# A change to a kernel

A Trainium2 kernel in raw Bass. Each change is traced through the code before it is run; then its result is given, and at the end why.

## The inputs

From the reference program:

~~~python
D_MODEL = 1024
BATCH = 1
SEQ = 512
DEPTH = 1
DEC_BATCH = 1
DEC_SEQ = 1024
PAST_LEN = 128
D_RNN = 1280
N_LRU_BLOCKS = 8
LRU_BLOCK = D_RNN // N_LRU_BLOCKS
LRU_C = 8.0
LRU_CONV_W = 4
LRU_CONV_PAD = (2, 1)
HEAD_DIM = 128
N_HEADS = D_MODEL // HEAD_DIM
N_KV_HEADS = 2
GROUP = N_HEADS // N_KV_HEADS
WINDOW = 128
BLOCK = 128
N_BUCKETS = 32
MAX_DISTANCE = 128
Q_DIM = N_HEADS * HEAD_DIM
KV_DIM = N_KV_HEADS * HEAD_DIM
D_FF = 3 * D_MODEL
FFN_CONV_W = 3
FFN_CONV_PAD = (1, 1)
ALPHA = (2.0 * DEPTH) ** 0.25
BETA = (8.0 * DEPTH) ** -0.25
LN_EPS = 1e-5
NEG_INF = -1e30
SPLIT_SIZES = (D_RNN, D_RNN, Q_DIM, KV_DIM, KV_DIM, D_MODEL, D_MODEL)
SPLIT_IDX = tuple(sum(SPLIT_SIZES[:i + 1]) for i in range(len(SPLIT_SIZES) - 1))
D_IN = sum(SPLIT_SIZES)
V_OFF = 2 * D_RNN + Q_DIM + KV_DIM
kernel_name = "hybrid_rglru_swa_encoder"
~~~

The reference program's inputs, by name, type and shape:

~~~text
x_prompt: float32 [1, 512, 1024]
x_sample: float32 [1, 1024, 1024]
rel_table: float32 [32, 8]
w_in: float32 [1, 1024, 6144]
b_in: float32 [1, 6144]
w_lru_conv: float32 [1, 4, 1280]
b_lru_conv: float32 [1, 1280]
w_rg_a: float32 [1, 2, 8, 160, 160]
b_rg_a: float32 [1, 2, 8, 160]
w_rg_x: float32 [1, 2, 8, 160, 160]
b_rg_x: float32 [1, 2, 8, 160]
lru_lambda: float32 [1, 2, 1280]
w_lru_out: float32 [1, 1280, 1024]
attn_sink: float32 [1, 8]
w_attn_out: float32 [1, 1024, 1024]
w_o: float32 [1, 1024, 1024]
b_o: float32 [1, 1024]
ln1_g: float32 [1, 1024]
ln1_b: float32 [1, 1024]
w_up: float32 [1, 1024, 6144]
b_up: float32 [1, 6144]
w_ffn_conv: float32 [1, 3, 6144]
b_ffn_conv: float32 [1, 6144]
w_down: float32 [1, 3072, 1024]
b_down: float32 [1, 1024]
ln2_g: float32 [1, 1024]
ln2_b: float32 [1, 1024]
~~~

## The kernel

This version passes the check below. Parts that the changes do not touch are left out, as marked.

~~~python
import math
from contextlib import ExitStack, contextmanager
import numpy as np
import concourse.bass as bass
from concourse import mybir
F32 = mybir.dt.float32
F32R = mybir.dt.float32r
ALU = mybir.AluOpType
ACT = mybir.ActivationFunctionType
P = 128
D_MODEL = 1024
KD = D_MODEL // P
D_RNN = 1280
BLOCKS = 8
BLOCK_CH = D_RNN // BLOCKS
REST = BLOCK_CH - P
HALF = P // REST
RT = BLOCKS + BLOCKS // HALF
# ... lines 19 to 25 left out
CH = 512
# ... lines 27 to 34 left out
SEQS = (1024, 512)
NAMES = ("x_sample", "x_prompt")
TMAX = max(SEQS)
# ... lines 38 to 54 left out
QKV_GROUP = ((0, 1, 2, 3, 1, 0), (0, 1, 0, 1, 0, 1))
# ... lines 56 to 69 left out
def first_slab(q, phase):
    return q * SLABS_SEQ + FIRST[phase]
# ... lines 72 to 93 left out
def build(nc, A, out):
    ctx = ExitStack()
    with ctx:
# ... lines 97 to 105 left out
        def part(start):
# ... lines 107 to 136 left out
        X = [wide, narrow]
# ... lines 138 to 144 left out
        tau = [[place(f"tau{n}{i}", [P, TMAX]) for i in range(2)] for n in range(2)]
# ... lines 146 to 178 left out
        YR = [[place(f"YR{n}", [P, RT - BLOCKS, TMAX], F32R) for n in "HL"], narrow_yr]
# ... lines 180 to 194 left out
        HL = place("HL", [P, FG, TMAX], F32R)
# ... lines 196 to 221 left out
        part(at_w)
        x_tok = [place(f"x_tok{i}", [P, SLAB])[:, 0:D_MODEL] for i in range(4)]
        part(at_gs)
        x1 = [place(f"x1{i}", [P, CH]) for i in range(2)]
        ps = ctx.enter_context(nc.psum_tensor("ps", [P, 8, CH], F32))
        def scratch(name, shape, dtype=F32):
            return nc.dram_tensor(name, shape, dtype).ap()
        w_split = scratch("w_split", (SLABS_SEQ, P, 2, SLAB))
        gs_dram = scratch("gs_dram", (BLOCKS, 96, GATEW))
# ... lines 231 to 238 stand in the diff
        def sem(name):
            return ctx.enter_context(nc.semaphore(name))
        class PerSeq:
            every = []
            def __init__(self, name):
                self.sem = sem(name)
                PerSeq.every.append(self.sem)
            def __getitem__(self, q):
                return self.sem
        def of_each(name):
            return [sem(f"{name}_{q}") for q in range(len(SEQS))]
# ... lines 250 to 258 left out
        slab_done = sem("slab_done")
# ... lines 260 to 277 left out
        gate_evac = of_each("gate_evac")
# ... lines 279 to 281 left out
        rest_moved = of_each("rest_moved")
# ... lines 283 to 287 left out
        scan_done = of_each("scan_done")
        y_ready = of_each("y_ready")
        y_stored = of_each("y_stored")
# ... lines 291 to 304 left out
        pt_split = PerSeq("pt_split")
        attn_full = PerSeq("attn_full")
# ... lines 307 to 312 stand in the diff
        gate_loaded = [PerSeq(f"gate_loaded{i}") for i in range(2)]
        z_stored = [PerSeq(f"z_stored{i}") for i in range(2)]
# ... lines 315 to 345 left out
        class Order:
            def __init__(self, eng, s):
                self.eng, self.sem, self.count, self.turns = eng, s, 0, 0
            def __call__(self, ins):
                self.count += 1
                ins.then_inc(self.sem, 1)
                self.eng.wait_ge(self.sem, self.turns + self.count)
# ... lines 353 to 361 left out
        def end_phase(eng, number, wait=True):
            eng.drain().then_inc(phase_end, 1)
            if wait:
                eng.wait_ge(phase_end, 3 * number)
# ... lines 366 to 376 left out
        REST_TILE = HALF
# ... lines 378 to 386 left out
        slab_at = {e: i for i, e in enumerate(order_lru)}
# ... lines 388 to 393 left out
        def group_free(eng, q, p):
            if p >= (2 + AHEAD if q else 2):
                last = proj_order[p - 2]
                if last[0] == "u":
                    eng.wait_ge(raw_read[q], channel_at[last[1:]] + 1)
                else:
                    eng.wait_ge(proj_evac[q], gelu_at[last] + 1)
        def feature_tile(h, jj):
            return BLOCKS + h if jj == REST_TILE else HALF * h + jj
        def behind_gates(h, jj):
            at = slab_at[("gates", h, jj)] + 1
            out = []
            while at < len(order_lru) and order_lru[at][0] != "gates":
# ... lines 407 to 409 left out
        phases = ["lru", "attn", "mlp"]
        def out_row(q, tt):
            last = SEQS[q] // P - 1
            if tt in (0, last):
                return raw[0][:, 0:D_MODEL]
            return raw[1][:, 0:D_MODEL] if tt == last - 1 else acc[:, tt - 1, :]
        def out_sem(q, tt):
# ... lines 417 to 422 stand in the diff
            return 4 if is_short(T) else 2
        def gate_bank(i, T):
            return 4 + i % 4 if is_short(T) else 4 + 2 * (i % 2)
        def stack_rests(eng, q, T, h, jj):
            eng.wait_ge(u_split[q], channel_at[(h, REST_TILE)] + 1)
            rows = slice(REST * jj, REST * (jj + 1))
            for n, src in enumerate((ur_head, ur_tail, ur_head)):
                eng.dma_start(u_stack[REST * n:REST * (n + 1), 0:T].bitcast(F32), src[rows, 0:T].bitcast(F32)).then_inc(stack_moved[q], 16)
        def move_rest_gates(eng, q, T, h, jj):
            eng.wait_ge(gate_evac[q], 5 * (HALF * h + jj + 1) + gate_banks(T))
            for m in range(4):
                eng.dma_start(sigr[m][REST * jj:REST * (jj + 1), 0:T],
                              sig_rest[REST * m:REST * (m + 1), 0:T]).then_inc(rest_moved[q], 16)
        def square(d, T):
            if is_short(T):
                return sq[:, d * T:(d + 1) * T]
            return (sq, sig_rest)[d][:, 0:T]
# ... lines 440 to 447 stand in the diff
                def load(s, slot, src, width=D_MODEL):
                    sp.wait_ge(split_done, s + 1)
                    sp.dma_start(raw[slot][:, 0:width], src).then_inc(raw_in[slot], 16)
                def save(s, slot, width=D_MODEL):
                    sp.wait_ge(split_done, s + 3)
                    sp.dma_start(w_split[s, :, :, 0:width], slabs[0][slot][:, :, 0:width].bitcast(F32)).then_inc(
                        w_saved[slot] if slot < 5 else wo_saved, 16)
# ... lines 455 to 479 stand in the diff
                        save(n - 2, n % 2, width_of[n - 2])
# ... lines 481 to 486 stand in the diff
                        stack_rests(sp, 0, T, 1, 0)
                blk = BLOCKS - 1
                def two_at_a_time(phase, array, width, width_ahead, between=lambda: None):
                    s0 = first_slab(0, phase)
                    for k in range(2):
                        load(s0 + k, k, array[k, :, :], width)
                        save(s0 + k - 2, k, width_ahead)
                        if phase == "attn" and order_lru[s0 + k - 2][0] == "gates":
                            sp.dma_start(gs_dram[blk, :, :], gs[:, :].bitcast(F32)).then_inc(gs_saved, 16)
                    between()
                    with sp.Fori(0, SLABS[phase] // 2 - 1) as i:
                        for k in range(2):
# ... lines 499 to 513 stand in the diff
                s0 = first_slab(0, "w_o")
                for n in range(KD):
                    load(s0 + n, n % 2, A["w_out"][n, :, :])
                    save(s0 + n - 2, slot_of(0, "w_o", n - 2) if n >= 2 else n)
                s0 = first_slab(0, "mlp")
# ... lines 519 to 521 left out
                with sp.Fori(0, NG - 1) as i:
# ... lines 523 to 527 left out
                for slot in range(5):
                    sp.wait_ge(w_saved[slot], 16 * TOTAL[0][slot])
                sp.wait_ge(wo_saved, 16 * 6)
                sp.wait_ge(gs_saved, 16 * BLOCKS)
                T = SEQS[1]
                mlp_end = first_slab(0, "mlp") + 12 * (NG - 1) + 3
                last_gates = None
                for n, (kind, h, jj) in enumerate(order_lru):
                    s = first_slab(1, "lru") + n
                    if n < 4:
                        if n == 3:
                            sp.wait_ge(x_split, 2 * KD)
# ... lines 540 to 542 left out
                    fetch(free, n, slot_of(1, "lru", n), width_of[n])
                    if kind == "gates":
                        blk = HALF * h + jj
                        if blk:
# ... lines 547 to 552 stand in the diff
                            store_y(sp, 1, T, h, jj - 2)
                    if (kind, h, jj) == ("g", 1, 0):
                        stack_rests(sp, 1, T, 1, 0)
                for phase, width in (("attn", D_MODEL), ("y_lru", SLAB), ("y_attn", D_MODEL)):
                    for n in range(SLABS[phase]):
                        free = first_slab(1, phase) + n - 4 + 3
# ... lines 559 to 561 left out
                        if (phase, n) in WITH:
                            k = WITH.index((phase, n))
                            sp.wait_ge(phase_end, 3 * end_of(1, "attn"))
                            fetch(free, FIRST["w_o"] + k, slot_of(1, "w_o", k))
                fetch(first_slab(1, "mlp") - SLABS["w_o"] - 4 + 3, FIRST["w_o"] + 6, slot_of(1, "w_o", 6))
                fetch(first_slab(1, "w_o") + 2, FIRST["w_o"] + 7, slot_of(1, "w_o", 7))
                s0 = first_slab(1, "mlp")
                for n in range(12):
                    if n == 1:
                        sp.wait_ge(res_taken[1], T // P - 2)
                    if n == 2:
                        sp.wait_ge(res_taken[1], T // P)
# ... lines 574 to 580 left out
            def _(pool):
                order = Order(pool, pool_step)
                pool.sem_inc(split_done, 2)
                def split(s, slot, landed, width, saves):
                    pool.wait_ge(raw_in[slot], landed)
                    pool.wait_ge(slab_done, s + 1)
# ... lines 587 to 601 left out
                if True:
                    q, T = 0, SEQS[0]
                    s0 = first_slab(q, "lru")
                    gate = 0
# ... lines 606 to 622 left out
                    for k in range(KD):
                        pool.wait_ge(raw_in[k % 2], landed(s0, k // 2, 0))
                        if k < 2:
                            pool.wait_ge(slab_done, first_slab(q, "y_lru") + SLABS["y_lru"] + 2)
                        elif k < 6:
                            pool.wait_ge(slab_done, s0 + 2)
# ... lines 629 to 632 left out
                        pool.tensor_tensor(tail, raw[k % 2][:, 0:D_MODEL], head.bitcast(F32), ALU.subtract).then_inc(split_done, 1)
                        pool.wait_ge(split_done, s0 + k + 3)
                    s0 = first_slab(q, "mlp")
                    def split_mlp(s, n, landed, free, saves):
                        slot = SLOT[n]
                        pool.wait_ge(raw_in[n % 2], landed)
                        pool.wait_ge(slab_done, free)
# ... lines 640 to 643 left out
                        pool.tensor_tensor(half(0, slot, 1)[:, 0:D_MODEL], raw[n % 2][:, 0:D_MODEL],
                                           half(0, slot, 0)[:, 0:D_MODEL].bitcast(F32), ALU.subtract).then_inc(split_done, 1)
# ... lines 646 to 661 left out
                for k in range(KD):
                    x_q, head, tail = (z[:, k, 0:T] for z in (x_in[q], *X[q]))
                    pool.wait_ge(x_head_done, KD * q + k + 1)
                    pool.tensor_tensor(tail, x_q, head.bitcast(F32), ALU.subtract).then_inc(x_split, 1)
# ... lines 666 to 671 left out
            def _(pe):
                pe.sem_inc(slab_done, 2)
# ... lines 674 to 685 left out
                def slab_in(q, phase, n, g=0):
                    if q == 0:
                        pe.wait_ge(split_done, first_slab(q, phase) + 12 * g + n + 3)
# ... lines 689 to 694 left out
                def project(group, T, phase, n, nk=KD, rhs=x_rhs, ready=None, g=0):
                    slab_in(q, phase, n, g)
                    product(group, T, nk, slab_lhs(slot_of(q, phase, n)), rhs, ready).then_inc(slab_done, 1)
                for q, T in enumerate(SEQS):
# ... lines 699 to 703 left out
                    def gates(h, jj):
# ... lines 705 to 707 left out
                        if q:
                            pe.wait_ge(stack_in, 16 * (BLOCKS + blk + 1))
# ... lines 710 to 713 left out
                        for m in range(5):
                            first = gate_bank(5 * blk + m, T)
                            pe.wait_ge(gate_evac[q], 5 * blk + m + 1)
# ... lines 717 to 725 left out
                            last.then_inc(gate_full[q] if m < 4 else slab_done, 1)
# ... lines 727 to 736 left out
                    for m in range(EARLY):
                        if m < 2:
                            group_free(pe, q, 20 + m)
                        else:
                            pe.wait_ge(gate_evac[q], 41 if m == 2 else 40 + gate_banks(T) - 1 if is_short(T) else 42)
                        project(m, T, "attn", m)
                    end_phase(pe, end_of(q, "lru"), wait=False)
# ... lines 744 to 749 left out
                    for kv in range(KV):
# ... lines 751 to 791 left out
                        def mixture_gates(n, side):
# ... lines 793 to 806 left out
                            if per_block == 2 or side == 1:
                                last.then_inc(slab_done, 1)
# ... lines 809 to 849 left out
                    s0 = first_slab(q, "y_lru")
                    def y_rhs(t, kk, c):
                        if kk < BLOCKS:
# ... lines 853 to 860 stand in the diff
                        slab_in(q, "y_lru", m)
                        y_product(m, range(BLOCKS))
                    for m in range(2):
                        y_product(m, range(BLOCKS, RT)).then_inc(slab_done, 1)
                    for m in range(2, KD):
                        pe.wait_ge(prod_taken[q], m + 1)
                        slab_in(q, "y_lru", m)
                        y_product(m, range(RT)).then_inc(slab_done, 1)
                    pe.wait_ge(at_in[q], 32 * (KD // 2))
                    for m in range(KD):
                        pe.wait_ge(prod_taken[q], KD + m + 1)
                        project(m % 2, T, "y_attn", m, KD, lambda t, kk, c: AT[q][t][:, kk, c * CH:(c + 1) * CH])
                    s0 = first_slab(q, "w_o")
                    nt = T // P
                    TH = T // 2
# ... lines 876 to 902 left out
                    for tt in range(nt // 2, nt):
# ... lines 904 to 908 left out
                        for k in range(KD):
                            last = mixed_out(tt, k)
                            if tt == nt - 1:
                                last.then_inc(slab_done, 1)
# ... lines 913 to 925 left out
                    def up_half(n, side):
                        at = side * TH
                        dst = ps[:, 2 * n + at // CH, at % CH:at % CH + TH]
# ... lines 929 to 941 left out
                    def down_part(g, tt, kk):
                        pair = (tt + 2) % 4
                        pe.wait_ge(h_split[q], FG * g + kk + 1)
# ... lines 945 to 951 left out
                    def down(g, first):
                        for kk in range(FG):
                            for tt in range(first):
# ... lines 955 to 960 left out
                                if tt == nt - 1:
                                    last.then_inc(slab_done, 1)
                                elif kk == FG - 1:
                                    last.then_inc(down_full[q], 1)
                        for tt in range(first, nt):
# ... lines 966 to 969 left out
                            for kk in range(FG):
                                last = down_part(g, tt, kk)
                                if tt == nt - 1:
                                    last.then_inc(slab_done, 1)
# ... lines 974 to 979 left out
                    up_half(0, 1).then_inc(slab_done, 1)
                    up_half(1, 1).then_inc(slab_done, 1)
# ... lines 982 to 1001 left out
            def _(act):
                order = Order(act, act_step)
                A1 = nc.scalar.activation
# ... lines 1005 to 1009 left out
                def load_x(q, first=0, end=KD // 2):
                    for i in range(first, end):
                        act.dma_start(x_in[q][:, 2 * i:2 * i + 2, 0:SEQS[q]],
                                      A[f"xT{q}"][2 * i:2 * i + 2, :, :].rearrange("k p t -> p k t")).then_inc(x_landed[i], 16)
                def head_of_x(q, k):
                    act.wait_ge(x_landed[k // 2], 16 * (q + 1))
                    A1(X[q][0][:, k, 0:SEQS[q]], x_in[q][:, k, 0:SEQS[q]], ACT.Copy).then_inc(x_head_done, 1)
                load_x(0, 0, 2)
                act.dma_start(cols[:, :], A["cols"]).then_inc(cols_in, 16)
                load_x(0, 2)
                act.dma_start(onehot[:, :], A["onehot"]).then_inc(consts_in, 16)
# ... lines 1021 to 1027 stand in the diff
                            head_of_x(0, k)
                        act.wait_ge(cols_in, 16)
                        act.wait_ge(consts_ready, 2)
                        A1(lam_t[1], lam_t[0], ACT.Exp, scale=-1.0).then_inc(exp_lam, 1)
                    def make_constants():
                        act.wait_ge(rel_mm, 1)
                        A1(rel_row[:, :], ps[0:HEADS, 7, :], ACT.Copy).then_inc(rel_evac, 1)
# ... lines 1035 to 1038 left out
                    s0 = first_slab(q, "lru")
                    def take_projection(e, dst, func, b):
                        n = proj_at[e]
                        act.wait_ge(slab_done, s0 + slab_at[e] + 3)
                        A1(dst, psum(group_of(q, n), T), func, bias=b).then_inc(proj_evac[q], 1)
                    def take_channels(h, jj):
                        e, k = ("u", h, jj), HALF * h + jj
                        tile = feature_tile(h, jj)
                        act.wait_ge(slab_done, s0 + slab_at[e] + 3)
                        if jj < REST_TILE and k >= 2:
                            act.wait_ge(input_gated[q], 5 * ((k - 2) // HALF) + (k - 2) % HALF + 1)
                        A1((ur[h] if jj == REST_TILE else u[jj % 2])[:, 0:T], psum(group_of(q, proj_at[e]), T), ACT.Identity,
                           scale=col("conv_w", 2 * RT + tile), bias=conv_c[:, tile:tile + 1]).then_inc(conv_begun[q], 1)
                    def take_gelu(h, jj):
                        last = 5 * (h - 1) + HALF if jj == REST_TILE else side_user(h, jj, T)
                        if last is not None and last >= 0:
                            act.wait_ge(y_ready[q], last + 2)
                        take_projection(("g", h, jj), gelu_gr[:, 0:T] if jj == REST_TILE else side(gelu_g, jj, T),
                                        ACT.Gelu_apprx_tanh, col("b_g", feature_tile(h, jj)))
                    def take(kind, h, jj):
                        take_channels(h, jj) if kind == "u" else take_gelu(h, jj)
# ... lines 1060 to 1066 stand in the diff
                            A1(r[d], r[d], ACT.Exp, scale=decay_p[:, bass.ds(d * RT + tile, 1)]).then_inc(decay_done[q], 1)
                        for d in range(2):
                            act.wait_ge(decay_done[q], 6 * n + d + 3)
                            if d and jj < REST_TILE and not is_short(T):
                                act.wait_ge(rest_moved[q], 64 * (HALF * h + jj + 2))
                            A1(square(d, T), r[d], ACT.Square).then_inc(decay_done[q], 1)
                    def roots(h, jj):
                        n = 5 * h + jj
                        for d in range(2):
                            act.wait_ge(q_ready[q], 2 * n + d + 1)
                            A1(tau[n % 2][d][:, 0:T], tau[n % 2][d][:, 0:T], ACT.Sqrt).then_inc(root_done[q], 1)
                    if q:
                        act.wait_ge(out_stored[1], 16 * out_count(0)[1])
                    take("u", 0, REST_TILE)
# ... lines 1081 to 1088 left out
                    for h in range(2):
                        for jj in range(HALF):
                            blk = HALF * h + jj
                            last = side_user(h, jj, T)
                            for m in range(4):
                                act.wait_ge(gate_full[q], 4 * blk + m + 1)
                                if last is not None:
                                    act.wait_ge(scan_done[q], 2 * last + 4)
                                A1(side(sig[m], jj, T), gate_psum(5 * blk + m, T), ACT.Sigmoid,
                                   bias=col("b_gate", 8 * m + blk)).then_inc(gate_evac[q], 1)
                            act.wait_ge(slab_done, s0 + slab_at[("gates", h, jj)] + 3)
                            act.wait_ge(rest_moved[q], 64 * (blk + 1))
                            if h and jj == 0:
                                roots(0, REST_TILE)
                            A1(sig_rest[:, 0:T], gate_psum(5 * blk + 4, T), ACT.Sigmoid,
                               bias=col("b_gate_rest", blk)).then_inc(gate_evac[q], 1)
# ... lines 1105 to 1108 left out
                            act.wait_ge(gate_evac[q], 5 * blk + 2 + gate_banks(T))
# ... lines 1110 to 1123 left out
                        act.wait_ge(rest_moved[q], 64 * (HALF * h + HALF + 1))
# ... lines 1125 to 1130 left out
                    def evict(kv, n):
                        g = 6 * kv + n
                        act.wait_ge(slab_done, first_slab(q, "attn") + KV_AT[kv] + n + 3)
# ... lines 1134 to 1138 left out
                        src = psum(QKV_GROUP[kv][n], T)
# ... lines 1140 to 1148 left out
                    act.wait_ge(raw_read[q], RT)
                    act.wait_ge(input_gated[q], RT - 1)
                    for n in range(2):
                        evict(0, n)
                    store_y(act, q, T, 1, REST_TILE)
                    end_phase(act, end_of(q, "lru"))
                    act.sem_inc(up_evac[q], 2)
                    s0 = first_slab(q, "attn")
                    nb = T // P
                    per_block = 2 // len(chunks(T))
                    def mix_gate(m, slab, src):
                        act.wait_ge(slab_done, slab + 3)
                        if m >= 2:
                            act.wait_ge(mix_stored[m % 2][q], 16 * (m // 2))
                        A1(mix_out[m % 2][:, 0:T], src, ACT.Identity, bias=col("b_mix", m)).then_inc(mix_taken[q], 1)
                    def load_gate(i):
                        act.dma_start(gate_in[q][i % 2][:, 0:T], gate_dram[q][i, :, :]).then_inc(gate_loaded[i % 2][q], 16)
# ... lines 1166 to 1171 stand in the diff
                        act.wait_ge(rel_stored, 16)
                        act.dma_start(bias[:, :, :], bass.AP(rel_dram.tensor, kv * GROUP * P * RELW + P - 1,
                                                             [[RELW - 1, P], [P * RELW, GROUP], [1, BAND]])).then_inc(bias_in[q], 16)
# ... lines 1175 to 1182 left out
                        def exps(n):
# ... lines 1184 to 1191 left out
                            A1(stat[:, 12:16], stat[:, 16:20], ACT.Exp).then_inc(exp_done[q], 1)
                        def fills(n):
                            return [MIX_AT[kv] + f for f in range(n * per_block, min(FILLS[kv], (n + 1) * per_block))]
                        def heads_of(n):
# ... lines 1196 to 1200 left out
                            for i in range(hi - lo):
                                act.wait_ge(probs_turned[q], before + i + 1)
                                A1(PTH[:, i, :], ps[:, 4 + i, :], ACT.Copy).then_inc(pt_head[q], 1)
# ... lines 1204 to 1210 left out
                            A1(AOH[blk % 3][:, :], ps[:, 7, :], ACT.Copy).then_inc(ao_head[q], 1)
                        def store(n):
                            blk = kv * nb + n
                            act.wait_ge(ao_split[q], blk + 1)
                            for dst, src in ((ah_dram[q], AOH), (al_dram[q], AOL)):
                                act.dma_start(dst[GROUP * kv:GROUP * (kv + 1), :, n * P:(n + 1) * P].rearrange("h p t -> p h t"),
                                              src[blk % 3][:, :].bitcast(F32).rearrange("p (h t) -> p h t", h=GROUP)).then_inc(ao_stored[blk % 3][q], 16)
                        exps(0)
                        for n in range(nb):
# ... lines 1220 to 1222 left out
                            for m in fills(n):
                                store_mix_gate(m)
# ... lines 1225 to 1241 stand in the diff
                                          src[q][2 * i:2 * i + 2, :, :].rearrange("k p t -> p k t")).then_inc(at_in[q], 16)
                    def sigmoid(i):
                        act.wait_ge(gate_loaded[i % 2][q], 16 * (i // 2 + 1))
                        A1(gate_in[q][i % 2][:, 0:T], gate_in[q][i % 2][:, 0:T], ACT.Sigmoid).then_inc(gate_ready[q], 1)
# ... lines 1246 to 1265 left out
                    TH = T // 2
                    def load_x_tok(tt):
                        act.dma_start(x_tok[tt % 4], A[f"x{q}"][tt * P:(tt + 1) * P, :]).then_inc(x_tok_in[tt % 4][q], 16)
                    for tt in range(4):
                        if tt % 2 == 0:
                            act.wait_ge(slab_done, s0 + 1 + tt // 2)
# ... lines 1272 to 1288 left out
                    for tt in range(nt):
# ... lines 1290 to 1294 left out
                        A1(ln_stat(tt % 4)[:, 2:3], ln_stat(tt % 4)[:, 1:2], ACT.Sqrt).then_inc(std_ready[q], 1)
# ... lines 1296 to 1298 left out
                    for dst, name in ((g1_row, "ln1_g"), (b1_row, "ln1_b"), (down_row, "b_down")):
                        act.dma_start(dst[:, :], A[name].partition_broadcast(P)).then_inc(rows_in[q], 16)
# ... lines 1301 to 1303 left out
                    with act.Fori(0, NG) as g:
                        for n in range(FG):
                            for k, dst in enumerate((v_raw, g_raw)):
                                act.wait_ge(slab_done, s0 + 12 * g + 2 * n + k + 3)
# ... lines 1308 to 1311 left out
                            A1(g_conv[:, 0:T], g_conv[:, 0:T], ACT.Gelu_apprx_tanh).then_inc(gelu_done[q], 1)
# ... lines 1313 to 1323 left out
                    for tt in range(nt):
# ... lines 1325 to 1327 left out
                        A1(stat[:, 2:3], stat[:, 4:5], ACT.Sqrt, scale=1.0 / D_MODEL, bias=eps).then_inc(std2[q], 1)
# ... lines 1329 to 1339 left out
            def _(dve):
# ... lines 1341 to 1344 left out
                def tell(ins, s, value):
                    ins.then_inc(s, 1)
                    dve.wait_ge(s, value)
# ... lines 1348 to 1383 left out
                for q, T in enumerate(SEQS):
# ... lines 1385 to 1392 left out
                    def convolve(h, jj):
                        number, tile = channel_at[(h, jj)], feature_tile(h, jj)
                        dst = ur[h] if jj == REST_TILE else u[jj % 2]
                        src = psum(group_of(q, proj_at[("u", h, jj)]), T)
                        dve.wait_ge(conv_begun[q], number + 1)
                        order(V.tensor_tensor(dst[:, 0:2], dst[:, 0:2], edge_l[:, 2 * tile:2 * tile + 2], ALU.subtract))
                        order(V.tensor_tensor(dst[:, T - 1:T], dst[:, T - 1:T], edge_r[:, tile:tile + 1], ALU.subtract))
                        for k, to, at in ((1, slice(1, T), slice(0, T - 1)), (0, slice(2, T), slice(0, T - 2)),
                                          (3, slice(0, T - 1), slice(1, T))):
                            ins = V.scalar_tensor_tensor(out=dst[:, to], in0=src[:, at], scalar=col("conv_w", RT * k + tile),
# ... lines 1403 to 1407 left out
                    def split_channels(h, jj):
                        src, head, tail = (ur[h], ur_head, ur_tail) if jj == REST_TILE else (u[jj % 2], u_head, u_tail)
# ... lines 1410 to 1412 left out
                    def decay_steps(h, jj, r, i, chan):
# ... lines 1414 to 1416 left out
                        for d in range(2):
                            dve.wait_ge(decay_done[q], 6 * n + 5 + d)
                            tau_d = tau[n % 2][d][:, 0:T]
                            tell(V.scalar_tensor_tensor(out=tau_d, in0=square(d, T), scalar=1.0, in1=tau_d, op0=ALU.add, op1=ALU.mult),
                                 q_ready[q], 2 * n + d + 1)
                    def recur(h, jj, r, i, gate, between=lambda: None):
                        n = 5 * h + jj
                        tau_j = [t[:, 0:T] for t in tau[n % 2]]
                        for d in range(2):
                            dve.wait_ge(root_done[q], 2 * n + d + 1)
                            order(V.tensor_tensor(i[d], i[d], tau_j[d], ALU.mult))
                            o, a, b = (z if d == 0 else z[:, ::-1] for z in (tau_j[d], r[d], i[d]))
                            tell(V.tensor_tensor_scan(o, a, b, 0.0, ALU.mult, ALU.add), scan_done[q], 2 * n + d + 3)
# ... lines 1430 to 1440 stand in the diff
                    if q == 0:
                        convolution_constants()
                        log_sigmoid_of_lambda()
                    convolve(0, REST_TILE)
                    split_channels(0, REST_TILE)
# ... lines 1446 to 1448 left out
                    for h in range(2):
                        for jj in range(HALF):
                            blk = HALF * h + jj
                            if blk < BLOCKS - 1 and blk != HALF:
                                dve.wait_ge(slab_done, s0 + slab_at[("gates", h, jj)] + 3)
                                split_channels((blk + 1) // HALF, (blk + 1) % HALF)
                            dve.wait_ge(gate_evac[q], 5 * blk + 5 + gate_banks(T) - 1)
# ... lines 1456 to 1461 left out
                            if jj < HALF - 1 and blk + 2 < BLOCKS:
                                convolve((blk + 2) // HALF, (blk + 2) % HALF)
                        dve.wait_ge(rest_moved[q], 64 * (HALF * h + HALF + 1))
                        r_i = [z[:, 0:T] for z in sigr]
                        decay_steps(h, REST_TILE, r_i[0:2], r_i[2:4], ur[h])
                        if h == 0:
                            convolve(1, 1)
                        recur(h, REST_TILE, r_i[0:2], r_i[2:4], gelu_gr[:, 0:T], split_next if h == 0 else (lambda: None))
                    end_phase(dve, end_of(q, "lru"))
                    if q:
                        dve.wait_ge(cleared, 1)
                        dve.drain()
# ... lines 1474 to 1479 stand in the diff
                            vps = ps[:, TURN_BANK[kv]:TURN_BANK[kv] + T // CH, :].rearrange("p a b -> p (a b)")
                            vh, vl = (z[:, 0:nb, :].rearrange("p a b -> p (a b)") for z in (VH, VL))
                            order(V.tensor_copy(vh, vps))
# ... lines 1483 to 1489 stand in the diff
                            if kv:
                                dve.wait_ge(scores_full[q], GROUP * nb)
                            dve.wait_ge(qkv_evac[q], g + 1)
                            order(V.tensor_copy(hd, qkv[g % 2][:, 0:T]))
                            tell(V.tensor_tensor(tl, qkv[g % 2][:, 0:T], hd.bitcast(F32), ALU.subtract),
# ... lines 1495 to 1531 left out
                        def tails_of(n):
# ... lines 1533 to 1535 left out
                            for i in range(hi - lo):
                                dve.wait_ge(pt_head[q], before + i + 1)
                                tell(V.tensor_tensor(PTL[:, i, :], ps[:, 4 + i, :], PTH[:, i, :].bitcast(F32), ALU.subtract),
# ... lines 1539 to 1542 left out
                            tell(V.tensor_tensor(AOL[blk % 3][:, :], ps[:, 7, :], AOH[blk % 3][:, :].bitcast(F32), ALU.subtract),
                                 ao_split[q], blk + 1)
                        shift(0)
                        for n in range(nb):
                            normalise(n)
# ... lines 1548 to 1554 stand in the diff
                        dve.wait_ge(gate_ready[q], m + 1)
                        if q == 0 and m >= 2:
                            dve.wait_ge(z_stored[m % 2][q], 16 * (m // 2))
                        gated = z_kept[m] if q else z_out[q][m % 2]
                        tell(V.tensor_tensor(gated[:, 0:T], psum(m % 2, T), gate_in[q][m % 2][:, 0:T], ALU.mult),
                             prod_taken[q], m + 3)
                    s0 = first_slab(q, "y_attn")
                    for m in range(KD):
                        mixed = gate_in[q][m % 2][:, 0:T]
                        dve.wait_ge(slab_done, s0 + m + 3)
                        dve.wait_ge(gate_ready[q], KD + m + 1)
                        tell(V.tensor_tensor(mixed, psum(m % 2, T), mixed, ALU.mult), prod_taken[q], KD + m + 3)
# ... lines 1567 to 1587 left out
                    TH = T // 2
# ... lines 1589 to 1592 left out
                    def add_residual(tt):
                        if tt < nt - 1:
                            dve.wait_ge(mixed_full[q], tt + 1)
                        else:
                            dve.wait_ge(slab_done, s0 + KD + 2)
# ... lines 1598 to 1633 left out
                    def pair(g, n):
# ... lines 1635 to 1646 left out
                        if n == 0:
                            dve.wait_ge(slab_done, s0 + 12 * g + 2)
# ... lines 1649 to 1651 left out
                    def wait_down(g, tt):
                        if tt < nt - 1:
                            dve.wait_ge(down_full[q], (nt - 1) * g + tt + 1)
                        else:
                            dve.wait_ge(slab_done, s0 + 12 * g + 14)
# ... lines 1657 to 1724 left out
def kernel(**inputs):
# ... lines 1726 to 1737 left out
    gates = np.concatenate([a["w_rg_a"][0], a["w_rg_x"][0]])
# ... lines 1739 to 1789 left out
~~~

## The check

Each version is built for the chip and then run in the instruction-level simulator with its race detector on. The run must end, and the outputs must be finite and agree with the reference within bounds. A version can fail by a data race, a semaphore race, a deadlock, NaN or inf, wrong values, a read of memory that it has not written, or a refusal by the build. The simulator fills memory that was never written with NaN and refuses most reads of bytes that still belong to an earlier tile. The race detector takes semaphore waits and drains, with what follows from them, as order. Queue order serves between TensorE's matmuls and transposes, except in the row-tile case below; on another engine it does not order a compute instruction's write after an earlier compute instruction's read, whatever the distance. It also counts as data races, when nothing orders them, two engines on one PSUM bank and 32-partition quadrant, reads included; two matmuls from different row tiles of one tiling mode into one bank and quadrant; and two Pool instructions in which different Q7 cores both read or both write the same 16 partitions, the cores being counted from each operand's start partition. A wait on an engine's compute instruction covers its earlier compute instructions. Most reads of SBUF or PSUM bytes last written under another tensor's name are refused, padding included.

## Change 1, to the kernel above

~~~diff
--- before.py
+++ after.py
@@ -231,8 +231,7 @@
         rel_rows = scratch("rel_rows", (HEADS, RELW))
         rel_dram = nc.dram_tensor("rel_dram", (HEADS, P, RELW), F32).ap()
         gate_dram = [scratch(f"gate_dram{q}", (16, P, T)) for q, T in enumerate(SEQS)]
-        yh_dram = [scratch(f"yh_dram{q}", (RT, P, T)) for q, T in enumerate(SEQS)]
-        yl_dram = [scratch(f"yl_dram{q}", (RT, P, T)) for q, T in enumerate(SEQS)]
+        y_dram = [scratch(f"y_dram{q}", (RT, P, T)) for q, T in enumerate(SEQS)]
         ah_dram = [scratch(f"ah_dram{q}", (HEADS, P, T)) for q, T in enumerate(SEQS)]
         al_dram = [scratch(f"al_dram{q}", (HEADS, P, T)) for q, T in enumerate(SEQS)]
         z_dram = scratch("z_dram", (KD, P, SEQS[0]))
@@ -307,6 +306,8 @@
         ao_head = PerSeq("ao_head")
         ao_split = PerSeq("ao_split")
         ao_stored = [PerSeq(f"ao_stored{i}") for i in range(3)]
+        y_head = PerSeq("y_head")
+        y_split = PerSeq("y_split")
         at_in = PerSeq("at_in")
         y_in = [PerSeq(f"y_in{i}") for i in range(RT // 2)]
         gate_ready = PerSeq("gate_ready")
@@ -417,6 +418,8 @@
             return out_stored[0 if tt in (0, SEQS[q] // P - 1) else 1]
         def out_count(q):
             return 2 * (q + 1), sum(T // P - 2 for T in SEQS[:q + 1])
+        def y_tile(q, t, k, T):
+            return X[q][t][:, k, 0:T] if k < BLOCKS else YR[q][t][:, k - BLOCKS, 0:T]
         def end_of(q, phase):
             return q * len(phases) + phases.index(phase) + 1
         def gate_banks(T):
@@ -440,8 +443,7 @@
         def store_y(eng, q, T, h, jj):
             tile, number = feature_tile(h, jj), 5 * h + jj
             eng.wait_ge(y_ready[q], number + 2)
-            eng.dma_start(yh_dram[q][tile, :, :], tau[number % 2][1][:, 0:T]).then_inc(y_stored[q], 16)
-            eng.dma_start(yl_dram[q][tile, :, :], tau[number % 2][0][:, 0:T]).then_inc(y_stored[q], 16)
+            eng.dma_start(y_dram[q][tile, :, :], tau[number % 2][0][:, 0:T]).then_inc(y_stored[q], 16)
         with nc.Block() as block:
             @block.sync
             def _(sp):
@@ -455,25 +457,27 @@
                 def fetch(free, s, slot, width=D_MODEL):
                     sp.wait_ge(slab_done, free)
                     sp.dma_start(slabs[1][slot][:, :, 0:width].bitcast(F32), w_split[s, :, :, 0:width]).then_inc(w_landed[slot], 16)
+                def stack_second(q, T, h):
+                    sp.wait_ge(slab_done, first_slab(q, "lru") + slab_at[("gates", h, 0)] + 3)
+                    stack_rests(sp, q, T, h, 1)
                 def moves_of_block(q, T, h, jj):
-                    if jj == 0:
-                        sp.wait_ge(slab_done, first_slab(q, "lru") + slab_at[("gates", h, jj)] + 3)
-                        stack_rests(sp, q, T, h, jj + 1)
-                        if h:
-                            sp.wait_ge(scan_done[q], 2 * REST_TILE + 4)
+                    if h and jj == 0:
+                        sp.wait_ge(scan_done[q], 2 * REST_TILE + 4)
                     move_rest_gates(sp, q, T, h, jj)
                     if jj:
                         stack_rests(sp, q, T, h, jj + 1)
                 T = SEQS[0]
                 width_of = [GATEW if e[0] == "gates" else D_MODEL for e in order_lru]
                 for n, (kind, h, jj) in enumerate(order_lru):
-                    if kind == "gates" and jj:
-                        moves_of_block(0, T, h, jj - 1)
                     if kind == "gates":
                         load(n, n % 2, A["w_gate"][HALF * h + jj, :, :], GATEW)
                         sp.dma_start(gs_raw[:, :], A["w_gate_rest"][HALF * h + jj, :, :]).then_inc(stack_in, 16)
                     else:
                         load(n, n % 2, A["w_" + kind][feature_tile(h, jj), :, :])
+                    if kind == "gates" and jj > 1:
+                        moves_of_block(0, T, h, jj - 1)
+                    if kind == "gates" and jj == 1:
+                        stack_second(0, T, h)
                     if n == 2:
                         sp.wait_ge(x_landed[KD // 2 - 1], 16)
                     if n >= 2:
@@ -481,6 +485,8 @@
                         if order_lru[n - 2][0] == "gates":
                             blk = HALF * order_lru[n - 2][1] + order_lru[n - 2][2]
                             sp.dma_start(gs_dram[blk, :, :], gs[:, :].bitcast(F32)).then_inc(gs_saved, 16)
+                    if kind == "gates" and jj == 1:
+                        moves_of_block(0, T, h, 0)
                     if kind == "gates" and jj > 1:
                         store_y(sp, 0, T, h, jj - 2)
                     if (kind, h, jj) == ("g", 1, 0):
@@ -499,15 +505,12 @@
                             load(s0 + 2 * i + k + 2, k, array[2 * i + k + 2, :, :], width)
                             save(s0 + 2 * i + k, k, width)
                 def load_y(q, T):
-                    sp.wait_ge(y_stored[q], 32 * (RT + 1))
+                    sp.wait_ge(y_stored[q], 16 * (RT + 1))
                     sp.wait_ge(slab_done, first_slab(q, "y_lru") + 2)
-                    for i in range(BLOCKS // 2):
-                        for dst, src in zip(X[q], (yh_dram, yl_dram)):
-                            for k in (2 * i, 2 * i + 1):
-                                sp.dma_start(dst[:, k, 0:T].bitcast(F32), src[q][k, :, :]).then_inc(y_in[i][q], 16)
+                    for k in range(BLOCKS):
+                        sp.dma_start(X[q][1][:, k, 0:T].bitcast(F32), y_dram[q][k, :, :]).then_inc(y_in[k // 2][q], 16)
                     if q:
-                        for dst, src in zip(YR[q], (yh_dram, yl_dram)):
-                            sp.dma_start(dst[:, :, 0:T].bitcast(F32), src[q][BLOCKS:RT, :, :].rearrange("k p t -> p k t")).then_inc(y_in[4][q], 16)
+                        sp.dma_start(YR[q][1][:, :, 0:T].bitcast(F32), y_dram[q][BLOCKS:RT, :, :].rearrange("k p t -> p k t")).then_inc(y_in[4][q], 16)
                 two_at_a_time("attn", A["w_qkv_mix"], D_MODEL, D_MODEL)
                 two_at_a_time("y_lru", A["w_lru"], SLAB, D_MODEL, lambda: load_y(0, T))
                 two_at_a_time("y_attn", A["w_attn"], D_MODEL, SLAB)
@@ -547,6 +550,8 @@
                             sp.wait_ge(slab_done, last_gates + 3)
                         last_gates = s
                         sp.dma_start(gs[:, :].bitcast(F32), gs_dram[blk, :, :]).then_inc(stack_in, 16)
+                        if jj == 1:
+                            stack_second(1, T, h)
                         if jj:
                             moves_of_block(1, T, h, jj - 1)
                         if jj > 1:
@@ -853,8 +858,7 @@
                             return x_rhs(t, kk, c)
                         return YR[q][t][:, kk - BLOCKS, c * CH:(c + 1) * CH]
                     def y_ready_of(kk):
-                        if kk % 2 == 0:
-                            pe.wait_ge(y_in[kk // 2][q], 64 if kk < BLOCKS else 32)
+                        pe.wait_ge(y_split[q], kk + 1)
                     def y_product(m, part):
                         return product(m % 2, T, RT, slab_lhs(slot_of(q, "y_lru", m)), y_rhs, y_ready_of, part)
                     for m in range(2):
@@ -1021,7 +1025,7 @@
                 act.dma_start(rel_tab[:, :], A["rel_tab"]).then_inc(consts_in, 16)
                 act.dma_start(ident[:, :], A["ident"]).then_inc(consts_in, 16)
                 for q, T in enumerate(SEQS):
-                    for s, n in ((gate_evac, gate_banks(T)), (rest_moved, 64), (y_stored, 32)):
+                    for s, n in ((gate_evac, gate_banks(T)), (rest_moved, 64), (y_stored, 16)):
                         act.sem_inc(s[q], n)
                     if q == 0:
                         for k in range(KD):
@@ -1060,7 +1064,7 @@
                     def decays(h, jj, r):
                         n, tile = 5 * h + jj, feature_tile(h, jj)
                         for d in range(2):
-                            act.wait_ge(y_stored[q], 32 * n)
+                            act.wait_ge(y_stored[q], 16 * n)
                             A1(tau[n % 2][d][:, 0:T], r[d], ACT.Tanh, scale=decay_n[:, bass.ds(d * RT + tile, 1)]).then_inc(decay_done[q], 1)
                         for d in range(2):
                             act.wait_ge(decay_done[q], 6 * n + d + 1)
@@ -1166,6 +1170,10 @@
                     def store_mix_gate(m):
                         act.wait_ge(mix_taken[q], m + 1)
                         act.dma_start(gate_dram[q][m, :, :], mix_out[m % 2][:, 0:T]).then_inc(mix_stored[m % 2][q], 16)
+                    def heads_of_y(part):
+                        for k in part:
+                            act.wait_ge(y_in[k // 2][q], 32 if k < BLOCKS else 16)
+                            A1(y_tile(q, 0, k, T), y_tile(q, 1, k, T).bitcast(F32), ACT.Copy).then_inc(y_head[q], 1)
                     for kv in range(KV):
                         if kv:
                             act.wait_ge(scores_out[q], GROUP * nb * kv)
@@ -1225,17 +1233,18 @@
                             if n:
                                 store(n - 1)
                         store(nb - 1)
+                    heads_of_y(range(RT if q else BLOCKS))
                     for k in range(3):
                         act.wait_ge(ao_stored[k][q], 32 * ((KV * nb - k + 2) // 3))
                     for k in range(2):
                         act.wait_ge(mix_stored[k][q], 16 * 8)
                     act.wait_ge(act_step, order.count)
                     end_phase(act, end_of(q, "attn"))
-                    for dst, src in zip(YR[q], (yh_dram, yl_dram)) if q == 0 else ():
-                        act.dma_start(dst[:, :, 0:T].bitcast(F32), src[q][BLOCKS:RT, :, :].rearrange("k p t -> p k t")).then_inc(y_in[4][q], 16)
                     if q == 0:
+                        act.dma_start(YR[q][1][:, :, 0:T].bitcast(F32), y_dram[q][BLOCKS:RT, :, :].rearrange("k p t -> p k t")).then_inc(y_in[4][q], 16)
                         load_gate(0)
                         load_gate(1)
+                        heads_of_y(range(BLOCKS, RT))
                     def load_attention(i):
                         for dst, src in zip(AT[q], (ah_dram, al_dram)):
                             act.dma_start(dst[:, 2 * i:2 * i + 2, 0:T].bitcast(F32),
@@ -1430,11 +1439,8 @@
                         order(V.tensor_tensor(tau_j[0], tau_j[0], tau_j[1], ALU.add))
                         between()
                         dve.wait_ge(proj_evac[q], gelu_at[("g", h, jj)] + 1)
-                        order(V.tensor_tensor(tau_j[0], tau_j[0], gate, ALU.mult))
-                        dve.wait_ge(y_stored[q], 32 * (n + 1))
-                        order(V.tensor_copy(tau_j[1].bitcast(F32R), tau_j[0]))
-                        tell(V.tensor_tensor(tau_j[0].bitcast(F32R), tau_j[0], tau_j[1], ALU.subtract),
-                             y_ready[q], n + 2)
+                        dve.wait_ge(y_stored[q], 16 * (n + 1))
+                        tell(V.tensor_tensor(tau_j[0], tau_j[0], gate, ALU.mult), y_ready[q], n + 2)
                     def split_next():
                         dve.wait_ge(slab_done, s0 + slab_at[("gates", 1, 0)] + 3)
                         split_channels(1, 1)
@@ -1474,6 +1480,11 @@
                     for s, n in ((prod_taken, 2), (mix_split, 2), (conv_done, 2), (down_added, 1)):
                         dve.sem_inc(s[q], n)
                     nb = T // P
+                    def tails_of_y(part):
+                        for k in part:
+                            dve.wait_ge(y_head[q], k + 1)
+                            tell(V.tensor_tensor(y_tile(q, 1, k, T), y_tile(q, 1, k, T).bitcast(F32),
+                                                 y_tile(q, 0, k, T).bitcast(F32), ALU.subtract), y_split[q], k + 1)
                     for kv in range(KV):
                         def split_values():
                             dve.wait_ge(v_turned[q], kv + 1)
@@ -1483,7 +1494,7 @@
                             tell(V.tensor_tensor(vl, vps, vh.bitcast(F32), ALU.subtract), v_split[q], kv + 1)
                         if kv == 0:
                             split_values()
-                            dve.wait_ge(y_stored[q], 32 * (RT + 1))
+                            dve.wait_ge(y_stored[q], 16 * (RT + 1))
                         for n in range(1, 6):
                             g = 6 * kv + n
                             hd, tl = (QH[:, n - 2, 0:T], QL[:, n - 2, 0:T]) if n >= 2 else (KH[:, 0:T], KL[:, 0:T])
@@ -1548,7 +1559,10 @@
                             if n + 1 < nb:
                                 shift(n + 1)
                             tails_of(n)
+                    tails_of_y(range(RT if q else BLOCKS))
                     end_phase(dve, end_of(q, "attn"))
+                    if q == 0:
+                        tails_of_y(range(BLOCKS, RT))
                     s0 = first_slab(q, "y_lru")
                     for m in range(KD):
                         dve.wait_ge(slab_done, s0 + m + 3)
~~~

### Trace

**Step 1. The diff, hunk by hunk.**
- `yh_dram` and `yl_dram` become one `y_dram[q]` of (RT=10, P, T).
- New PerSeq semaphores `y_head` and `y_split`.
- New helper `y_tile`: X[q][t] for k<8, YR[q][t] for k=8,9.
- `store_y`: one DMA from `tau[n%2][0]`, +16 on `y_stored`.
- SP: `stack_second` is cut out of `moves_of_block`. In q=0 the gate slab and `gs_raw` loads come before the moves. For jj=1 the moves follow the save.
- `load_y`: only X[q][1] is loaded (and YR[1][1] for q=1); the total is 16*(RT+1).
- q=1 on SP: `stack_second` before the moves at jj=1.
- PE: `y_ready_of` waits on `y_split`.
- ACT: initial `y_stored` 16, decays wait 16*n, `heads_of_y` before the end of attn; for q=0, YR[0][1] is loaded and tiles 8,9 rounded after it.
- DVE: `recur` ends with one multiply; `tails_of_y` before and after `end_phase`; wait 16*(RT+1).

**Step 2. Does the y_stored count still protect tau?** ACT adds 16 at the start. Store n adds 16. Decays n writes `tau[n%2]` and must follow store n-2. Stores 0..n-2 give 16+16(n-1)=16n.
- n=0: waits 0. n=1: waits 16, met by the initial increment. n=2: waits 32, so store 0 landed. n=9: waits 144, stores 0..7.

Could store n-1 supply part of the 16n? Store n-1 needs `y_ready` n+1, told by recur n-1, which first waits `y_stored` 16n, that is stores 0..n-2 complete. Only one store is in flight at a time. The moved wait `dve.wait_ge(y_stored[q], 16 * (n + 1))` before the `tell` keeps this, and the count is unambiguous.

**Step 3. tau[..][1], no longer stored.** ACT's Tanh of n writes it. Its last DVE reader in n-2 is `order(V.tensor_tensor(tau_j[0], tau_j[0], tau_j[1], ALU.add))`, completed before `y_ready` n, hence before store n-2, hence before 16n. Ordered. The gelu buffer's last reader is the multiply that now carries `y_ready`, so `act.wait_ge(y_ready[q], last + 2)` still covers it.

**Step 4. Totals.** Ten stores plus 16 is 176 = 16*11. SP in `load_y` and DVE before the q/k splits wait exactly that. The DRAM reads of `y_dram` follow all its writes. The YR[0] read issued by ACT comes after ACT's own `heads_of_y` waits on `y_in`, whose DMAs SP issued after 176.

**Step 5. Overwriting X.** DMA into X[q][1] follows `slab_done` first_slab(y_lru)+2; with the initial 2, every attn slab has been multiplied. ACT's write of X[q][0] follows `y_in`, so it inherits that order against PE's reads. Pool's earlier read of the head is in front of `x_split`, upstream of PE; the PE waits on it are left out.
- Counts: `y_in[0]` gets 2 DMAs, 32, and k=0,1 wait 32. k=7 waits `y_in[3]` 32. k=8,9 wait `y_in[4]` 16, one DMA carrying both tiles. All agree.

**Step 6. Head and tail.** ACT reads X[1] as F32 and writes X[0] as F32R, the form `head_of_x` uses. DVE waits `y_head` k+1, then writes X[1] in place over the same pattern from two SBUF inputs starting at partition 0. ACT's read of X[1] precedes `y_head`, so there is no write over a pending read. PE waits `y_split` kk+1, which follows both the tail and, through `y_head`, the head. For kk=9 that is 10, and the increments total 8+2 in q=0 and 10 in q=1. head + tail equals the fp32 y, the same split as before.

**Step 7. YR[0] and the phase.** In q=0 the YR[0][1] DMA and the activation into YR[0][0] both follow ACT's `end_phase`, which waits for all three engines. DVE's tails 8,9 follow its own `end_phase`. In q=1 both halves of YR[1] were already loaded before the phase end, so the ACT write falls in the same window.

**Step 8. Does the phase end deadlock?** ACT and DVE now wait on `y_in` before `end_phase(attn)`. In q=0 SP reaches `load_y` after load(s0+1) and save(s0-1), needing `split_done` s0+2, slab s0-1 split. That needs earlier PE slabs, not the phase end. Then it waits `slab_done` s0+2, the last attn slab. ACT has taken all mixture gates and attention before `heads_of_y`, so PE can get there. No cycle.

In q=1 the place of `load_y(1, T)` is in left-out lines. The printed `sp.wait_ge(phase_end, 3 * end_of(1, "attn"))` would be a cycle if it came first in SP's order. WITH is not printed. y_lru slab 4's fetch needs y_lru slab 0 finished, so the load must stand by then. A w_o prefetch placed even earlier would be unusual, but this stays a residual risk.

**Step 9. The SP reorder in q=0.** Can load of gates (h,jj) at n block on moves not yet issued? It waits `split_done` n+1, slab n-2 split, for which Pool waits `slab_done` n-1, slab n-4 done. Pending are the moves of block jj-1 and the stacking for jj. For jj>1 the stack for jj-1 was issued at the previous gates slab. ACT's rest evacuation for jj-1 needs `rest_moved` 64*(blk+1), moves through jj-2, also issued. ACT's square of jj-1 does await the pending moves, but a slab at n-4 lies before or at gates jj-1 with the two or three projections between gates that 20 projections over 8 gate slabs suggest. The exact order is left out.
- jj=1: `stack_second` waits gates (h,0) done, which uses only stack (h,0). Save n-2 waits the same `split_done` n+1. Then moves(h,0); for h=1 it waits `scan_done` 12, from the h=0 rest recur, which uses nothing of gates (1,1).

**Step 10. Buffers touched earlier.** raw[n%2] is guarded by `split_done` n+1. `gs_raw` was formerly also behind the moves' `gate_evac` wait. Now Pool's read for the previous gates slab, at n-3 or earlier, precedes slab n-2's split in Pool's queue, and a wait covers earlier instructions. u_stack: `stack_second` keeps its `slab_done` wait; for jj>1 `move_rest_gates` waits the evacuation of all five gates first. In q=1 the sequence on SP is unchanged.

**Step 11. New semaphores across sequences.** Both are PerSeq, so they join `PerSeq.every`. Their first q=1 use lies in attn, after DVE's `dve.wait_ge(cleared, 1)`. Their last q=0 waits are in y_lru, upstream of later phase ends. The clearing code is left out. Two more semaphores is small growth.

**Step 12. Weighing.** No printed line gives a race, wrong count or illegal operand. The riskiest new access is ACT's write of X[q][0] ahead of the attn phase end, closed by SP's `slab_done` wait in `load_y` followed by `y_in`. The remaining doubt is a deadlock in q=1 from SP's unseen order, then the gate-slab spacing. The forecast is a pass.

Verdict before the run: it passes the check (chance of passing: 79 in 100).

### Result

The version passed the check. It also gave the right result on a Trainium2 chip.

## Why change 1 passed

A near version failed with a semaphore race:

~~~text
SemaphoreRace: SP (I-338) increments semaphore 175:y_stored_0 from 96 to 112 and is not ordered after Activation (I-13352)'s wait for it >= 96, which can be met by Activation (I-13324) (incremented it to 96) and also by this update: on hardware the wait may pass after either.
~~~

From that version to this one:

~~~diff
--- before.py
+++ after.py
@@ -1440,4 +1440,5 @@
                         between()
                         dve.wait_ge(proj_evac[q], gelu_at[("g", h, jj)] + 1)
+                        dve.wait_ge(y_stored[q], 16 * (n + 1))
                         tell(V.tensor_tensor(tau_j[0], tau_j[0], gate, ALU.mult), y_ready[q], n + 2)
                     def split_next():
~~~

`y_stored[q]` counts one +16 per store on top of an initial 16, so `act.wait_ge(y_stored[q], 16 * n)` in `decays` is sound only if its value names stores 0 to n-2. The line that keeps this is `dve.wait_ge(y_stored[q], 16 * (n + 1))` before the `tell` in `recur`. Store n waits `y_ready` n+2, which that `tell` gives only after stores 0 to n-1 have landed, so one store is in flight at a time.

The old code had the wait in front of the `tensor_copy` into `tau_j[1]`. That copy is gone and no memory hazard now asks for the wait, but the count still does.

The near version drops only this line. Then store 5 (SP, 96 to 112) is ordered neither after the wait of `decays` for n=6, which is 16 * 6 = 96, nor after the increments that this wait counts. Store 4, likely Activation I-13324, brings the count to 96. With the line, recur 5 waits 96 before it gives `y_ready` 7, on which store 5 waits.

The message names one half of the rule; an increment that the wait did not count is also safe when it is ordered after the increments that the wait counted, which is what the line provides. The Trainium skill's DMA page states the chip's side: two DMAs in flight that share a semaphore can fill each other's counts. The near version was not run on a chip.

The trace in hindsight. The forecast was right. Step 2 decided it: it asked whether store n-1 could supply part of 16n and closed that with the moved wait, the very line the near version lacks. Its values recount: 32 at n=2 is store 0, 144 at n=9 is stores 0 to 7. Step 12 ranked the write of `X[q][0]` as riskiest, while the near version broke at step 2's place. Steps 7 and 8 rest on the unprinted place of `load_y(1, T)`, steps 9 and 10 on the unprinted slab order, step 11 on unprinted clearing code. The pass and the chip run settle the deadlock doubts of steps 8 and 9 for this version.

To carry over. When a change removes the buffer write that a semaphore wait stood before, check whether the wait also keeps DMAs that share one counting semaphore one at a time, and recount which stores can meet each threshold.
